# A change to a kernel

A Trainium2 kernel in Tile for eight cores. Each change is traced through the code before it is run; then its result is given, and at the end why.

## The inputs

From the reference program:

~~~python
D_MODEL = 1024
BATCH = 1
SEQ = 512
DEPTH = 2
N_MIXERS = 2
DN_HEADS = 8
DN_HEAD_DIM = 128
DN_INNER = DN_HEADS * DN_HEAD_DIM
DN_CONV = 4
DN_CHUNK = 64
DN_IN_COLS = 4 * DN_INNER + 2 * DN_HEADS
CV_WIDTH = 31
MEM_LEN = 256
XA_HEADS = 4
XA_HEAD_DIM = D_MODEL // XA_HEADS
D_FF = 4 * D_MODEL
N_DN_LAYERS = (DEPTH + 1) // 2
N_CV_LAYERS = DEPTH // 2
RMS_EPS = 1e-6
LN_EPS = 1e-5
kernel_name = "hybrid_deltanet_conformer_xattn_trunk"
~~~

The reference program's inputs, by name, type and shape, before any split over the cores:

~~~text
x: bfloat16 [1, 512, 1024]
mem: bfloat16 [1, 256, 1024]
dn_norm: bfloat16 [1, 1024]
dn_w_in: bfloat16 [1, 1024, 4112]
dn_w_conv: bfloat16 [1, 4, 3072]
dn_a_log: bfloat16 [1, 8]
dn_dt_bias: bfloat16 [1, 8]
dn_out_norm: bfloat16 [1, 128]
dn_w_out: bfloat16 [1, 1024, 1024]
cv_norm: bfloat16 [1, 1024]
cv_w_pw1: bfloat16 [1, 1024, 2048]
cv_b_pw1: bfloat16 [1, 2048]
cv_w_dw: bfloat16 [1, 31, 1024]
cv_b_dw: bfloat16 [1, 1024]
cv_ln_g: bfloat16 [1, 1024]
cv_ln_b: bfloat16 [1, 1024]
cv_w_pw2: bfloat16 [1, 1024, 1024]
cv_b_pw2: bfloat16 [1, 1024]
xa_norm: bfloat16 [2, 1024]
xa_mem_norm: bfloat16 [2, 1024]
xa_w_q: bfloat16 [2, 1024, 1024]
xa_w_kv: bfloat16 [2, 1024, 2048]
xa_w_o: bfloat16 [2, 1024, 1024]
mlp_norm: bfloat16 [2, 1024]
mlp_w_up: bfloat16 [2, 1024, 4096]
mlp_w_down: bfloat16 [2, 4096, 1024]
final_norm: bfloat16 [1024]
~~~

## The kernel

This version passes the check below.

~~~python
from concourse import bass, mybir
F16 = mybir.dt.float16
BF = mybir.dt.bfloat16
F32 = mybir.dt.float32
AF = mybir.ActivationFunctionType
OP = mybir.AluOpType
AX = mybir.AxisListType
GROUPS = [list(range(8))]
C8 = ("core_a", "core_b", "hbm")
P = 128
def input_shard_spec():
    return {
        "dn_a_log": (None, C8),
        "dn_dt_bias": (None, C8),
        "dn_w_out": (None, None, C8),
        "cv_norm": (None, C8),
        "cv_w_dw": (None, None, C8),
        "cv_b_dw": (None, C8),
        "cv_ln_g": (None, C8),
        "cv_ln_b": (None, C8),
        "cv_w_pw2": (None, None, C8),
        "cv_b_pw2": (None, C8),
        "xa_w_o": (None, None, C8),
        "mlp_norm": (None, C8),
        "mlp_w_up": (None, None, C8),
        "mlp_w_down": (None, C8, None),
        "final_norm": (C8,),
    }
def kernel(tc, ins, outs):
    nc = tc.nc
    out = outs[0]
    V, G, T = nc.vector, nc.gpsimd, nc.tensor
    class Act:
        def __init__(self):
            self.load, self.seen = None, []
        def _dep(self, a, b):
            tc.add_manual_dep(a.ins, b.ins.name, mybir.DependencyInfo(mybir.DependencyClass.NoSync, mybir.DependencyReason.DATA), reason="table order")
        def preload(self, name):
            i = nc.scalar.preload_act_table_set(name)
            for s in self.seen:
                self._dep(i, s)
            self.load, self.seen = i, []
        def activation(self, *a, **k):
            i = nc.scalar.activation(*a, **k)
            if a[2] in (AF.Ln, AF.Exp, AF.Silu, AF.Tanh):
                self._dep(i, self.load)
                self.seen.append(i)
            return i
        def copy(self, *a, **k):
            return nc.scalar.copy(*a, **k)
    A = Act()
    A.preload("natural_log_exp_and_others")
    pid = nc.partition_id()
    head = pid // 2
    MM = 0.131
    XCH = 3.0
    import contextlib
    es = contextlib.ExitStack()
    with es:
        W = es.enter_context(tc.sbuf_pool(name="W", bufs=1))
        R = es.enter_context(tc.sbuf_pool(name="R", bufs=2))
        R1 = es.enter_context(tc.sbuf_pool(name="R1", bufs=1))
        X = es.enter_context(tc.sbuf_pool(name="X", bufs=1))
        TF = es.enter_context(tc.sbuf_pool(name="TF", bufs=12))
        TH = es.enter_context(tc.sbuf_pool(name="TH", bufs=4))
        PP = es.enter_context(tc.psum_pool(name="PP", bufs=8))
        EN = mybir.EngineType
        es.enter_context(tc.manual_schedule(engines={EN.SP}))
        KB = 1024
        def ps(shape=(P, 512), dt=F32):
            return PP.tile(list(shape), dt, name="ps")
        def tf():
            return TF.tile([P, 256], F32, name="tf")
        def th(dt):
            return TH.tile([P, 256], dt, name="th")
        def hxt(h):
            return R.tile([P, 2080], F16, name=f"hx{h}")
        def rx8(t):
            return t[:, 0:2048].rearrange("p (r f) -> p r f", r=8)
        def bc(ap, n):
            return ap.unsqueeze(1).broadcast_to([ap.shape[0], n, ap.shape[1]])
        def kp(ap):
            return ap.rearrange("(k p) f -> p k f", p=P)
        def w(shape, dt, name):
            return W.tile(shape, dt, name=name)
        d = w
        def sl(t):
            return slice(t * P, (t + 1) * P)
        HS = [slice(0, 256), slice(256, 512)]
        dma = nc.sync.dma_start
        xr = X.tile([P, 4, 1024], BF, name="xr", offset=0)
        xh = X.tile([P, 8, 512], F16, name="xh", offset=8 * KB)
        win = X.tile([P, 4, 8, P], BF, name="win", offset=16 * KB)
        memr = X.tile([P, 2, 1024], BF, name="memr", offset=24 * KB)
        rows = w([P, P], BF, "rows")
        rows2 = w([P, P], BF, "rows2")
        V.memset(rows[:], 0.0)
        V.memset(rows2[:], 0.0)
        rp = {}
        cnt = [0, 0]
        def row(which, name, ap, n):
            c = cnt[which]
            rp[name] = (which, c)
            dma(out=(rows, rows2)[which][c:c + n, :], in_=ap)
            cnt[which] += n
        def r128(ap):
            return ap.rearrange("l (k p) -> (l k) p", p=P)
        wba = w([P, 8, 2], BF, "wba")
        sc2 = w([P, 2], BF, "sc2")
        w_in = ins["dn_w_in"][0]
        def load_x(t):
            dma(out=xr[:, t, :], in_=ins["x"][0, t * P:(t + 1) * P, :])
        def load_in(j):
            dma(out=win[:, j], in_=kp(w_in[:, bass.ds(pid * P + 1024 * j, P)]))
        load_x(0)
        row(0, "dng", r128(ins["dn_norm"][:, :]), 8)
        load_x(1)
        for j in (1, 0):
            row(0, f"conv{j}", ins["dn_w_conv"][0, :, bass.ds(pid * P + 1024 * j, P)], 4)
        load_in(1)
        row(0, "conv2", ins["dn_w_conv"][0, :, bass.ds(pid * P + 2048, P)], 4)
        for j in range(2):
            dma(out=wba[:, :, j:j + 1], in_=kp(w_in[:, bass.ds(pid + 4096 + 8 * j, 1)]))
        load_x(2)
        dma(out=sc2[:, 0:1], in_=ins["dn_dt_bias"][0:1, 0:1].broadcast_to([P, 1]))
        load_x(3)
        dma(out=sc2[:, 1:2], in_=ins["dn_a_log"][0:1, 0:1].broadcast_to([P, 1]))
        load_in(2)
        row(1, "dno", ins["dn_out_norm"][:, :], 1)
        row(1, "xag", r128(ins["xa_norm"][:, :]), 16)
        row(1, "memg", r128(ins["xa_mem_norm"][:, :]), 16)
        load_in(0)
        row(1, "mlpg", ins["mlp_norm"][:, :], 2)
        row(1, "cvg", ins["cv_norm"][:, :], 1)
        row(1, "b1a", ins["cv_b_pw1"][0:1, bass.ds(pid * P, P)], 1)
        load_in(3)
        row(1, "b1g", ins["cv_b_pw1"][0:1, bass.ds(pid * P + 1024, P)], 1)
        row(1, "dw", ins["cv_w_dw"][0], 31)
        row(1, "bdw", ins["cv_b_dw"][:, :], 1)
        dma(out=memr[:], in_=ins["mem"][0].rearrange("(t p) f -> p t f", p=P))
        row(1, "lng", ins["cv_ln_g"][:, :], 1)
        row(1, "lnb", ins["cv_ln_b"][:, :], 1)
        row(1, "b2", ins["cv_b_pw2"][:, :], 1)
        wkv, wq, wo, wup, wdn = {}, {}, {}, {}, {}
        def load_xa(l):
            wkv[l] = w([P, 2, 8, 256], BF, "wkv")
            for j in range(2):
                dma(out=wkv[l][:, j], in_=kp(ins["xa_w_kv"][l][:, bass.ds(head * 256 + 1024 * j, 256)]))
                if j == 0:
                    wq[l] = w([P, 8, 256], BF, "wq")
                    dma(out=wq[l][:], in_=kp(ins["xa_w_q"][l][:, bass.ds(head * 256, 256)]))
        def load_o(l, **at):
            wo[l] = (X if at else W).tile([P, 8, P], BF, name=f"wo{l}", **at)
            dma(out=wo[l][:], in_=kp(ins["xa_w_o"][l]))
        def load_mlp(l, *at):
            wup[l] = X.tile([P, 8, 512], BF, name=f"wup{l}", offset=at[0]) if at else w([P, 8, 512], BF, f"wup{l}")
            dma(out=wup[l][:], in_=kp(ins["mlp_w_up"][l]))
            wdn[l] = X.tile([P, 4, 1024], BF, name=f"wdn{l}", offset=at[1]) if at else w([P, 4, 1024], BF, f"wdn{l}")
            dma(out=wdn[l][:], in_=kp(ins["mlp_w_down"][l]))
        load_xa(0)
        xc = w([P, 4, P], BF, "xc")
        dma(out=xc[:], in_=ins["x"][0, :, bass.ds(pid * P, P)].rearrange("(t p) f -> p t f", p=P))
        wout = w([P, 8, P], BF, "wout")
        dma(out=wout[:], in_=kp(ins["dn_w_out"][0]))
        load_o(0)
        load_mlp(0)
        fnb = w([P, P], BF, "fnb")
        dma(out=fnb[:], in_=ins["final_norm"][:].unsqueeze(0).broadcast_to([P, P]))
        def blockdiag(tile, b):
            G.memset(tile[:], 1.0)
            n = P // b
            t3 = tile[:].rearrange("p (n b) -> p n b", b=b)
            G.affine_select(out=t3, in_=t3, pattern=[[-b, n], [0, b]], compare_op=OP.is_ge, fill=0.0, base=0, channel_multiplier=1)
            G.affine_select(out=t3, in_=t3, pattern=[[b, n], [0, b]], compare_op=OP.is_ge, fill=0.0, base=b - 1, channel_multiplier=-1)
        idb = w([P, P], BF, "idb")
        G.memset(idb[:], 1.0)
        G.affine_select(out=idb[:], in_=idb[:], pattern=[[-1, P]], compare_op=OP.is_equal, fill=0.0, base=0, channel_multiplier=1)
        id16 = w([P, P], F16, "id16")
        V.tensor_copy(out=id16[:], in_=idb[:])
        idf = w([P, P], F32, "idf")
        V.tensor_copy(out=idf[:], in_=idb[:])
        onesb = w([P, P], BF, "onesb")
        V.memset(onesb[:], 1.0)
        onesf = w([P, P], F32, "onesf")
        V.memset(onesf[:], 1.0)
        onesk = w([8, P], F32, "onesk")
        V.memset(onesk[:], 1.0 / 1024)
        cst = w([P, 4], F32, "cst")
        V.memset(cst[:, 0:1], 1e-6)
        V.memset(cst[:, 1:2], 1e-5)
        V.memset(cst[:, 2:3], -2.772588722239781)
        V.memset(cst[:, 3:4], -0.5 * 4.852030263919617)
        e6, e5, ln16, qsc = (cst[:, i:i + 1] for i in range(4))
        triu = d([P, P], F32, "triu")
        G.memset(triu[:], 1.0)
        G.affine_select(out=triu[:], in_=triu[:], pattern=[[1, P]], compare_op=OP.is_ge, fill=0.0, base=0, channel_multiplier=-1)
        madd = d([P, P], F32, "madd")
        G.memset(madd[:], 0.0)
        G.affine_select(out=madd[:], in_=madd[:], pattern=[[1, P]], compare_op=OP.is_ge, fill=-1e30, base=0, channel_multiplier=-1)
        lvl = {}
        prev = id16
        for b in (2, 4, 8, 16, 32, 64, 128):
            bd = d([P, P], F16, f"bd{b}")
            if b < 128:
                blockdiag(bd, b)
            else:
                G.memset(bd[:], 1.0)
            m = d([P, P], F16, f"lv{b}")
            G.tensor_tensor(out=m[:], in0=bd[:], in1=prev[:], op=OP.subtract)
            lvl[b // 2] = m
            prev = bd
        upad = w([P, 32 + 512], F16, "upad")
        V.memset(upad[:, 0:32], 0.0)
        pre = [d([P, 516], F16, f"pre{j}") for j in range(3)]
        for j in range(3):
            V.memset(pre[j][:, 0:4], 0.0)
        vpar = nc.vector.partition_id() % 2
        ppar = nc.tensor.partition_id() % 2
        prms = []
        def params(rw_):
            pt = ps((P, P), BF)
            T.transpose(pt[:, :], rw_[:, :], idb[:])
            prm = w([P, P], F32, f"prm{len(prms)}")
            V.tensor_copy(out=prm[:], in_=pt[:])
            prms.append(prm)
        def col(name, i=0, n=1):
            which, c = rp[name]
            return prms[which][:, c + i:c + i + n]
        scf = w([P, 2], F32, "scf")
        nal = d([P, 1], F32, "nal")
        hres = w([P, 512], F32, "hres")
        cdiag = d([P, 12, P], BF, "cdiag")
        ddiag = w([P, 31, P], BF, "ddiag")
        dn = [{}, {}]
        def t2(h, dt, name):
            dn[h][name] = d([P, 256], dt, f"{name}{h}")
            return dn[h][name]
        def v2(ap):
            return ap[:].rearrange("p (t f) -> p t f", f=P)
        def xpart(h):
            ssx = d([P, 2], F32, f"ssx{h}")
            for i in range(2):
                t = 2 * h + i
                pk = ps((P, 1024), BF)
                for k in range(8):
                    T.transpose(pk[:, sl(k)], xr[:, t, sl(k)], idb[:])
                if t == 0:
                    params(rows)
                jk = R1.tile([P, 8, 256], F16, name="part0")
                if t != 1:
                    A.activation(jk[:, 0:4, :], xr[:, t, :].rearrange("p (a b) -> p a b", a=4), AF.Square, accum_out=ssx[:, i:i + 1])
                else:
                    V.scalar_tensor_tensor(out=jk[:, 0:4, :], in0=xr[:, t, :].rearrange("p (a b) -> p a b", a=4), scalar=1.0, in1=xr[:, t, :].rearrange("p (a b) -> p a b", a=4), op0=OP.mult, op1=OP.mult, accum_out=ssx[:, i:i + 1])
                V.tensor_tensor(out=xh[:, 0:5, sl(t)], in0=pk[:, 0:640].rearrange("p (k f) -> p k f", f=P), in1=col("dng", 0, 5).unsqueeze(2).broadcast_to([P, 5, P]), op=OP.mult)
                for k in range(5, 8):
                    A.activation(xh[:, k, sl(t)], pk[:, sl(k)], AF.Copy, scale=col("dng", k))
                yield 0.7, 0.8
            psx = ps((P, 256))
            for i in range(2):
                T.matmul(psx[:, sl(i)], lhsT=ssx[:, i:i + 1].broadcast_to([P, P]), rhs=idf[:], start=True, stop=True)
            rx = t2(h, F32, "rx")
            A.activation(rx[:], psx[:], AF.Ln, bias=e6, scale=1.0 / 1024)
            A.activation(rx[:], rx[:], AF.Exp, scale=-0.5)
            rxc = d([P, 2], F32, f"rxc{h}")
            A.activation(rxc[:], ssx[:], AF.Ln, bias=e6, scale=1.0 / 1024)
            A.activation(rxc[:], rxc[:], AF.Exp, scale=-0.5)
            dn[h]["rxc"] = rxc
            yield 0.5, 0.5, f"x{h}"
        def proj_in(h, j):
            pj = ps((P, 256))
            for k in range(8):
                T.matmul(pj[:], lhsT=win[:, j, k, :], rhs=xh[:, k, HS[h]], start=(k == 0), stop=(k == 7))
            return pj
        def conv_silu(h, j, nm, dt):
            pj = proj_in(h, j)
            if h == 0:
                for i in range(4):
                    V.tensor_scalar(out=cdiag[:, 4 * j + i, :], in0=idb[:], scalar1=col(f"conv{j}", i), scalar2=None, op0=OP.mult)
            V.tensor_tensor(out=pre[j][:, 4 + 256 * h:260 + 256 * h], in0=pj[:], in1=dn[h]["rx"][:], op=OP.mult)
            yield 8 * MM, 0.7
            pc = ps((P, 256))
            for i in range(4):
                T.matmul(pc[:], lhsT=cdiag[:, 4 * j + i, :], rhs=pre[j][:, 1 + i + 256 * h:257 + i + 256 * h], start=(i == 0), stop=(i == 3))
            yield 4 * MM, 0.2
            sg = tf()
            V.tensor_scalar(out=sg[:], in0=pc[:], scalar1=-40.0, scalar2=None, op0=OP.max)
            sigm(sg)
            o = dn[h][nm] = tf() if dt == F32 else t2(h, dt, nm)
            V.tensor_tensor(out=o[:], in0=pc[:], in1=sg[:], op=OP.mult)
            yield 0, 2.2
        def sigm(sg):
            A.activation(sg[:], sg[:], AF.Exp, scale=-1.0)
            A.activation(sg[:], sg[:], AF.Ln, bias=1.0)
            A.activation(sg[:], sg[:], AF.Exp, scale=-1.0)
        def l2(h, nm, bias, E):
            src = dn[h][nm]
            sq = th(BF)
            A.activation(sq[:], src[:], AF.Square)
            yield 0, 0.4
            p = ps((P, 256))
            T.matmul(p[:], lhsT=onesb[:], rhs=sq[:], start=True, stop=True)
            r = tf()
            A.activation(r[:], p[:], AF.Ln, bias=e6)
            if bias is None:
                A.activation(r[:], r[:], AF.Exp, scale=-0.5)
            else:
                A.activation(r[:], r[:], AF.Exp, scale=-0.5, bias=bias)
            n = t2(h, F16, nm + "n")
            E.tensor_tensor(out=n[:], in0=src[:], in1=r[:], op=OP.mult)
            yield MM, 1.3
        def gates(h):
            D_ = dn[h]
            yield f"x{h}"
            if h == 0:
                V.tensor_copy(out=scf[:], in_=sc2[:])
                A.activation(nal[:], scf[:, 1:2], AF.Exp)
            pab = ps((P, 2, 2))
            for i in range(2):
                for k in range(8):
                    T.matmul(pab[:, i, :], lhsT=xh[:, k, sl(2 * h + i)], rhs=wba[:, k, :], start=(k == 0), stop=(k == 7))
            ab = d([P, 2, 2], F32, f"ab{h}")
            V.tensor_tensor(out=ab[:], in0=pab[:], in1=D_["rxc"][:].unsqueeze(2).broadcast_to([P, 2, 2]), op=OP.mult)
            sp, sp2, g_, ncol = (d([P, 2], F32, f"{n}{h}") for n in ("sp", "sp2", "g_", "ncol"))
            beta = d([P, 2], F32, f"beta{h}")
            A.activation(sp[:], ab[:, :, 1], AF.Abs, bias=scf[:, 0:1])
            V.tensor_scalar(out=beta[:], in0=ab[:, :, 0], scalar1=-80.0, scalar2=None, op0=OP.max)
            A.activation(sp[:], sp[:], AF.Exp, scale=-1.0)
            A.activation(sp[:], sp[:], AF.Ln, bias=1.0)
            A.activation(beta[:], beta[:], AF.Exp, scale=-1.0)
            V.tensor_scalar(out=sp2[:], in0=ab[:, :, 1], scalar1=scf[:, 0:1], scalar2=0.0, op0=OP.add, op1=OP.max)
            V.tensor_tensor(out=sp[:], in0=sp[:], in1=sp2[:], op=OP.add)
            V.tensor_scalar(out=g_[:], in0=sp[:], scalar1=nal[:], scalar2=-1.0, op0=OP.mult, op1=OP.mult)
            V.tensor_scalar(out=beta[:], in0=beta[:], scalar1=1.0, scalar2=None, op0=OP.add)
            V.reciprocal(out=beta[:], in_=beta[:])
            yield 0.8, 2.0
            pgb = ps((P, 256))
            for i in range(2):
                T.matmul(pgb[:, sl(i)], lhsT=g_[:, i:i + 1].broadcast_to([P, P]), rhs=triu[:], start=True, stop=True)
            pgc = ps((P, 2))
            T.matmul(pgc[:], lhsT=triu[:], rhs=g_[:], start=True, stop=True)
            pbb = ps((P, 256))
            for i in range(2):
                T.matmul(pbb[:, sl(i)], lhsT=beta[:, i:i + 1].broadcast_to([P, P]), rhs=idf[:], start=True, stop=True)
            V.tensor_scalar(out=ncol[:], in0=pgc[:], scalar1=-1.0, scalar2=None, op0=OP.mult)
            E_ = tf()
            V.tensor_tensor(out=v2(E_), in0=v2(pgb), in1=bc(madd[:], 2), op=OP.add)
            dT = t2(h, F16, "dT")
            for i in range(2):
                A.activation(dT[:, sl(i)], E_[:, sl(i)], AF.Exp, bias=ncol[:, i:i + 1])
            dTb = t2(h, F16, "dTb")
            V.scalar_tensor_tensor(out=dTb[:], in0=pbb[:], scalar=-1.0, in1=dT[:], op0=OP.mult, op1=OP.mult)
            egc = t2(h, F32, "egc")
            A.activation(egc[:], pgb[:], AF.Exp)
            eg = d([P, 6], F32, f"eg{h}")
            A.activation(eg[:, 0:2], ncol[:], AF.Exp, scale=-1.0)
            V.tensor_tensor(out=eg[:, 2:4], in0=v2(pgb)[:, :, 127], in1=ncol[:], op=OP.add)
            A.activation(eg[:, 2:4], eg[:, 2:4], AF.Exp)
            V.scalar_tensor_tensor(out=eg[:, 4:6], in0=eg[:, 0:2], scalar=-1.0, in1=beta[:], op0=OP.mult, op1=OP.mult)
            D_["eg"], D_["beta"] = eg, beta
            yield 1.4, 1.2, f"g{h}"
        def qside(h):
            yield f"x{h}"
            yield from conv_silu(h, 0, "q", F32)
            yield from l2(h, "q", qsc, G)
            yield f"kn{h}"
            qd = t2(h, F16, "qd")
            G.tensor_tensor(out=qd[:], in0=dn[h]["qn"][:], in1=dn[h]["egc"][:], op=OP.mult)
            pai = ps((P, 256))
            for i in range(2):
                T.matmul(pai[:, sl(i)], lhsT=dn[h]["kn"][:, sl(i)], rhs=dn[h]["qn"][:, sl(i)], start=True, stop=True)
            ai = t2(h, F16, "ai")
            V.tensor_tensor(out=ai[:], in0=pai[:], in1=dn[h]["dT"][:], op=OP.mult)
            yield 0.2, 0.6, f"q{h}"
        def kside(h):
            yield f"kn{h}"
            yield f"g{h}"
            eg = dn[h]["eg"]
            pkt = ps((P, 256), F16)
            for i in range(2):
                T.transpose(pkt[:, sl(i)], dn[h]["kn"][:, sl(i)], id16[:])
            kgT, kdT = t2(h, F16, "kgT"), t2(h, F16, "kdT")
            for i in range(2):
                A.activation(kgT[:, sl(i)], pkt[:, sl(i)], AF.Copy, scale=eg[:, 4 + i:5 + i])
                V.tensor_scalar(out=kdT[:, sl(i)], in0=pkt[:, sl(i)], scalar1=eg[:, 2 + i:3 + i], scalar2=None, op0=OP.mult)
            yield 0.2, 0.8, f"kg{h}"
        def vside(h):
            yield f"x{h}"
            yield from conv_silu(h, 2, "v", F16)
            yield f"g{h}"
            pvt = ps((P, 256), F16)
            for i in range(2):
                T.transpose(pvt[:, sl(i)], dn[h]["v"][:, sl(i)], id16[:])
            vbT = t2(h, F16, "vbT")
            for i in range(2):
                V.tensor_scalar(out=vbT[:, sl(i)], in0=pvt[:, sl(i)], scalar1=dn[h]["beta"][:, i:i + 1], scalar2=None, op0=OP.mult)
            yield 0.2, 0.8, f"v{h}"
        def zside(h):
            yield f"x{h}"
            pz = proj_in(h, 3)
            zr = tf()
            V.tensor_tensor(out=zr[:], in0=pz[:], in1=dn[h]["rx"][:], op=OP.mult)
            sg = tf()
            G.tensor_scalar(out=sg[:], in0=zr[:], scalar1=-40.0, scalar2=0.0, op0=OP.max, op1=OP.add)
            sigm(sg)
            zs = t2(h, F32, "zs")
            G.tensor_tensor(out=zs[:], in0=zr[:], in1=sg[:], op=OP.mult)
            yield 8 * MM, 2.5, f"z{h}"
        state = {}
        def delta(h):
            D_ = dn[h]
            yield from xpart(h)
            yield from conv_silu(h, 1, "k", F32)
            yield from l2(h, "k", None, V)
            yield 0, 0, f"kn{h}"
            yield f"g{h}"
            kn = D_["kn"]
            pU = ps((P, 256))
            for i in range(2):
                T.matmul(pU[:, sl(i)], lhsT=kn[:, sl(i)], rhs=kn[:, sl(i)], start=True, stop=True)
            U = t2(h, F16, "U")
            V.tensor_tensor(out=U[:], in0=pU[:], in1=D_["dTb"][:], op=OP.mult)
            Fs = {}
            for b in (1, 2, 4, 8, 16, 32, 64):
                f = t2(h, F16, f"F{b}_")
                (V if b in (1, 2) else G).tensor_tensor(out=v2(f), in0=v2(U), in1=bc(lvl[b][:], 2), op=OP.mult)
                Fs[b] = f
            def pairs(nm):
                return [[d([P, P], F16, f"{nm}{j}_{2 * h + i}") for i in range(2)] for j in range(2)]
            def evac(i, out, p):
                if i == 0:
                    V.tensor_copy(out=out[:], in_=p[:])
                else:
                    A.copy(out[:], p[:])
            Z, TT, Vt = pairs("Z"), pairs("T"), pairs("V")
            for i in range(2):
                V.tensor_tensor(out=Z[0][i][:], in0=id16[:], in1=Fs[1][:, sl(i)], op=OP.add)
            yield 0.2, 1.3
            for i in range(2):
                p = ps((P, P), F16)
                T.transpose(p[:], Z[0][i][:], id16[:])
                evac(i, TT[0][i], p)
            yield 0.15, 0.5
            cur = 0
            for b in (2, 4, 8, 16, 32, 64):
                nx = 1 - cur
                for i in range(2):
                    p = ps((P, P))
                    T.matmul(p[:], lhsT=id16[:], rhs=id16[:], start=True, stop=False)
                    T.matmul(p[:], lhsT=Fs[b][:, sl(i)], rhs=TT[cur][i][:], start=False, stop=True)
                    evac(i, Vt[cur][i], p)
                yield 0.28, 0.5
                for i in range(2):
                    p = ps((P, P))
                    T.matmul(p[:], lhsT=Vt[cur][i][:], rhs=Z[cur][i][:], start=True, stop=True)
                    if b < 64:
                        p2 = ps((P, P))
                        T.matmul(p2[:], lhsT=Z[cur][i][:], rhs=Vt[cur][i][:], start=True, stop=True)
                        evac(i, TT[nx][i], p2)
                    evac(i, Z[nx][i], p)
                yield 0.28, 0.65
                cur = nx
            Zf = Z[cur]
            yield f"kg{h}"
            yield f"v{h}"
            wT = [d([P, P], F16, f"wT{h}{i}") for i in range(2)]
            for i in range(2):
                p = ps((P, P))
                T.matmul(p[:], lhsT=D_["kgT"][:, sl(i)], rhs=Zf[i][:], start=True, stop=True)
                A.copy(wT[i][:], p[:])
            po = ps((P, 256))
            for i in range(2):
                t = 2 * h + i
                pv = ps((P, P))
                T.matmul(pv[:], lhsT=Zf[i][:], rhs=D_["vbT"][:, sl(i)], start=True, stop=(t == 0))
                if i == 0 and t > 0:
                    yield 0.3, 0
                    yield "S1"
                if t > 0:
                    S16, Sf = state["S"]
                    T.matmul(pv[:], lhsT=wT[i][:], rhs=S16[:], start=False, stop=True)
                vn = d([P, P], F16, f"vn{t}")
                V.tensor_copy(out=vn[:], in_=pv[:])
                if i == 0:
                    yield f"q{h}"
                if t > 0:
                    T.matmul(po[:, sl(i)], lhsT=S16[:], rhs=D_["qd"][:, sl(i)], start=True, stop=False)
                yield 0.2, 0.45
                if t < 3:
                    pS = ps((P, P))
                    T.matmul(pS[:], lhsT=D_["kdT"][:, sl(i)], rhs=vn[:], start=True, stop=True)
                    S16n = d([P, P], F16, f"S16_{t}")
                    Sn = d([P, P], F32, f"S_{t}")
                    if t == 0:
                        V.tensor_copy(out=S16n[:], in_=pS[:])
                        A.copy(Sn[:], pS[:])
                    else:
                        gl = D_["egc"][:, i * P + 127:i * P + 128]
                        V.scalar_tensor_tensor(out=S16n[:], in0=Sf[:], scalar=gl, in1=pS[:], op0=OP.mult, op1=OP.add)
                        V.scalar_tensor_tensor(out=Sn[:], in0=Sf[:], scalar=gl, in1=pS[:], op0=OP.mult, op1=OP.add)
                    state["S"] = (S16n, Sn)
                T.matmul(po[:, sl(i)], lhsT=vn[:], rhs=D_["ai"][:, sl(i)], start=(t == 0), stop=True)
                yield 0.2, 0.45, f"S{t}"
            osq = th(BF)
            A.activation(osq[:], po[:], AF.Square)
            yield f"z{h}"
            oz = tf()
            V.scalar_tensor_tensor(out=oz[:], in0=po[:], scalar=col("dno"), in1=D_["zs"][:], op0=OP.mult, op1=OP.mult)
            yield 0, 0.5
            pq = ps((P, 256))
            T.matmul(pq[:], lhsT=onesb[:], rhs=osq[:], start=True, stop=True)
            ro = tf()
            A.activation(ro[:], pq[:], AF.Ln, bias=e6, scale=1.0 / 128)
            A.activation(ro[:], ro[:], AF.Exp, scale=-0.5)
            og = R.tile([P, 256], F16, name=f"pay{h}")
            V.tensor_tensor(out=og[:], in0=oz[:], in1=ro[:], op=OP.mult)
            D_["og"] = og
        KA, VM = {}, {}
        mm = {}
        def memprep():
            ssm = d([P, 2], F32, "ssm")
            for t in range(2):
                jk = R1.tile([P, 8, 256], F16, name="part0")
                V.scalar_tensor_tensor(out=jk[:, 4:8, :], in0=memr[:, t, :].rearrange("p (a b) -> p a b", a=4), scalar=1.0, in1=memr[:, t, :].rearrange("p (a b) -> p a b", a=4), op0=OP.mult, op1=OP.mult, accum_out=ssm[:, t:t + 1])
                yield 0, 1.2
            rmc = w([P, 2], F32, "rmc")
            A.activation(rmc[:], ssm[:], AF.Ln, bias=e6, scale=1.0 / 1024)
            A.activation(rmc[:], rmc[:], AF.Exp, scale=-0.5)
            yield 0, 0.6
            pm = ps((P, 256))
            for t in range(2):
                T.matmul(pm[:, sl(t)], lhsT=rmc[:, t:t + 1].broadcast_to([P, P]), rhs=idf[:], start=True, stop=True)
            rmb = w([P, 256], F32, "rmb")
            V.tensor_copy(out=rmb[:], in_=pm[:])
            memT = w([P, 8, 256], BF, "memT")
            mm.update(rmc=rmc, rmb=rmb, memT=memT)
            yield 0.5, 0
            for k in range(0, 8, 2):
                pk = ps((P, 2, 256), BF)
                for kk in range(2):
                    for t in range(2):
                        T.transpose(pk[:, kk, sl(t)], memr[:, t, (k + kk) * P:(k + kk + 1) * P], idb[:])
                A.copy(memT[:, k:k + 2, :], pk[:])
                yield 0.3, 0.3
        def memside(l):
            if l == 0:
                yield from memprep()
            mn = w([P, 8, 256], F16, "mn")
            for k in range(8):
                G.tensor_scalar(out=mn[:, k, :], in0=mm["memT"][:, k, :], scalar1=col("memg", 8 * l + k), scalar2=1.0, op0=OP.mult, op1=OP.mult)
            wqT = X.tile([P, 2, 1024], BF, name=f"wqT{l}", offset=24 * KB)
            for j in range(2):
                p = ps((P, 1024), BF)
                for k in range(8):
                    T.transpose(p[:, sl(k)], wq[l][:, k, sl(j)], idb[:])
                for i in range(2):
                    (V.tensor_copy if i else A.copy)(wqT[:, j, i * 512:(i + 1) * 512], p[:, i * 512:(i + 1) * 512])
                yield 0.6, 0.3
            KT = w([P, 2, 256], F16, "KT")
            for j in range(2):
                p = ps((P, 256))
                for k in range(8):
                    T.matmul(p[:], lhsT=wkv[l][:, 0, k, sl(j)], rhs=mn[:, k, :], start=(k == 0), stop=(k == 7))
                V.tensor_tensor(out=KT[:, j, :], in0=p[:], in1=mm["rmb"][:], op=OP.mult)
                yield 8 * MM, 0.3
            Vm = w([P, 2, 256], F16, f"Vm{l}")
            Am = w([P, 8, 256], F16, f"Am{l}")
            KA[l], VM[l] = Am, Vm
            for m in range(2):
                p = ps((P, 256))
                for k in range(8):
                    T.matmul(p[:], lhsT=mn[:, k, sl(m)], rhs=wkv[l][:, 1, k, :], start=(k == 0), stop=(k == 7))
                A.activation(Vm[:, m, :], p[:], AF.Copy, scale=mm["rmc"][:, m:m + 1])
                yield 8 * MM, 0.3
            for k in range(8):
                p = ps((P, 256))
                for j in range(2):
                    T.matmul(p[:], lhsT=wqT[:, j, sl(k)], rhs=KT[:, j, :], start=(j == 0), stop=(j == 1))
                if k % 2:
                    V.tensor_scalar(out=Am[:, k, :], in0=p[:], scalar1=col("xag", 8 * l + k), scalar2=None, op0=OP.mult)
                else:
                    A.activation(Am[:, k, :], p[:], AF.Copy, scale=col("xag", 8 * l + k))
                yield 2 * MM, 0.3
            yield 0, 0.3, f"mem{l}"
        def memory():
            yield 0, 9.0
            params(rows2)
            hr = ps((P, 512), BF)
            for t in range(4):
                T.transpose(hr[:, sl(t)], xc[:, t, :], idb[:])
            V.tensor_copy(out=hres[:], in_=hr[:])
            yield 0.3, 0.5, "hres"
            yield from memside(0)
            for j in range(31):
                G.tensor_scalar(out=ddiag[:, j, :], in0=idb[:], scalar1=col("dw", j), scalar2=1.0, op0=OP.mult, op1=OP.mult)
            yield "xa1"
            yield from memside(1)
        late = {}
        def loads():
            yield "x0"
            yield "x1"
            for n in ("k", "q", "v", "z", "g"):
                for h in range(2):
                    yield f"{n}{h}" if n != "k" else f"kn{h}"
            load_mlp(1, 0, 8 * KB)
            late["pw1"] = pw1 = X.tile([P, 2, 8, P], BF, name="pw1", offset=16 * KB)
            for j in range(2):
                dma(out=pw1[:, j], in_=kp(ins["cv_w_pw1"][0][:, bass.ds(pid * P + 1024 * j, P)]))
            late["pw2"] = pw2 = X.tile([P, 8, P], BF, name="pw2", offset=20 * KB)
            dma(out=pw2[:], in_=kp(ins["cv_w_pw2"][0]))
            load_o(1, offset=22 * KB)
            yield 0, 0, "loads"
            yield "mem0"
            load_xa(1)
            yield 0, 6.0, "xa1"
        def exchange(h, parts):
            with tc.collective(replica_groups=GROUPS, shared_outs=[p[0] for p in parts], sems=len(parts), stream=f"s{h}") as cc:
                incs = []
                for i, (dst, src, kind, pat) in enumerate(parts):
                    incs.append(cc.remote_dma_broadcast_einops(dst, src, remote_sem=cc.sems[i], **{kind: pat}))
                for i, (dst, src, kind, pat) in enumerate(parts):
                    cc.wait_inc(cc.sems[i], incs[i], acquire=[dst])
        AGP = "R p f -> S p R f"
        A2AP = "R p S f -> S p R f"
        ROWP = "R p f -> S (R p) f"
        def gather(h, src):
            dst = rx8(hxt(h))
            exchange(h, [(dst, src, "repeat", AGP)])
            return dst
        def half(h):
            hv = hres[:, HS[h]]
            def proj(src, wt, pair=False):
                p = ps((P, 256))
                for k in range(8):
                    if pair:
                        rhs = src.rearrange("p r (j t) -> p r j t", j=2)[:, 2 * (k // 2):2 * (k // 2) + 2, k % 2, :]
                    else:
                        rhs = src[:, k, :]
                    T.matmul(p[:], lhsT=wt[:, k, :], rhs=rhs, start=(k == 0), stop=(k == 7))
                return p
            def send(p, base, gain=None, scaled=None):
                pay = R.tile([P, 256], F16, name=f"pay{h}")
                if gain is None:
                    V.tensor_tensor(out=pay[:], in0=p[:], in1=base, op=OP.add)
                else:
                    V.scalar_tensor_tensor(out=pay[:], in0=p[:], scalar=gain, in1=scaled, op0=OP.mult, op1=OP.add)
                V.tensor_tensor(out=hv, in0=p[:], in1=base, op=OP.add)
                sq = th(BF)
                A.activation(sq[:], hv, AF.Square)
                yield 0, 1.1
                pr = ps((1, 256))
                T.matmul(pr[:], lhsT=onesb[:, 0:1], rhs=sq[:], start=True, stop=True)
                rw = R1.tile([1, 512], F32, name=f"rw{h}")
                A.copy(rw[:, 0:256], pr[:])
                hx = rx8(hxt(h))
                rr = R1.tile([8, 512], F32, name=f"rr{h}")
                exchange(h, [(hx, pay[:], "repeat", AGP), (rr[:, 0:256], rw[:, 0:256], "repeat", ROWP)])
                st["hx"], st["rr"] = hx, rr
                yield MM, 2.3
            def rbc(rr):
                p = ps((P, 256))
                T.matmul(p[:], lhsT=onesf[0:8, :], rhs=rr[:, 0:256], start=True, stop=True)
                r = tf()
                A.activation(r[:], p[:], AF.Ln, bias=e6, scale=1.0 / 1024)
                A.activation(r[:], r[:], AF.Exp, scale=-0.5)
                return r
            def scaled_res(gain):
                t = R1.tile([P, 256], F32, name=f"hg{h}")
                V.tensor_scalar(out=t[:], in0=hv, scalar1=gain, scalar2=None, op0=OP.mult)
                return t
            def xattn(l):
                hx, rr = st["hx"], st["rr"]
                p = ps((P, 256))
                for k in range(8):
                    T.matmul(p[:], lhsT=hx[:, k, bass.ds(ppar * P, P)], rhs=KA[l][:, k, :], start=(k == 0), stop=(k == 7))
                rsel = R1.tile([8, P], F32, name=f"rsel{h}")
                V.tensor_copy(out=rsel[:], in_=rr[:, bass.ds(vpar * P, P)])
                p2 = ps((P, 1))
                T.matmul(p2[:], lhsT=rsel[:], rhs=onesf[0:8, 0:1], start=True, stop=True)
                rs = R1.tile([P, 4], F32, name=f"rs{h}")
                A.activation(rs[:, 0:1], p2[:], AF.Ln, bias=e6, scale=1.0 / 1024)
                A.activation(rs[:, 0:1], rs[:, 0:1], AF.Exp, scale=-0.5, bias=ln16)
                V.reduce_max(out=rs[:, 1:2], in_=p[:], axis=AX.X)
                V.tensor_scalar(out=rs[:, 2:3], in0=rs[:, 1:2], scalar1=rs[:, 0:1], scalar2=-1.0, op0=OP.mult, op1=OP.mult)
                pe = R1.tile([P, 256], F16, name=f"pe{h}")
                A.activation(pe[:], p[:], AF.Exp, scale=rs[:, 0:1], bias=rs[:, 2:3], accum_out=rs[:, 3:4])
                iv = R1.tile([P, 1], F32, name=f"iv{h}")
                V.reciprocal(out=iv[:], in_=rs[:, 3:4])
                dg = R1.tile([P, P], F16, name=f"dg{h}")
                V.tensor_scalar(out=dg[:], in0=id16[:], scalar1=iv[:], scalar2=None, op0=OP.mult)
                yield 8 * MM + 0.1, 2.2
                ptr = ps((P, 256))
                for m in range(2):
                    T.matmul(ptr[:, sl(m)], lhsT=pe[:, sl(m)], rhs=dg[:], start=True, stop=True)
                pT_ = R1.tile([P, 256], F16, name=f"pT{h}")
                V.tensor_copy(out=pT_[:], in_=ptr[:])
                hg = scaled_res(col("mlpg", l))
                yield MM, 0.7
                po_ = ps((P, 256))
                for j in range(2):
                    for m in range(2):
                        T.matmul(po_[:, sl(j)], lhsT=VM[l][:, m, sl(j)], rhs=pT_[:, sl(m)], start=(m == 0), stop=(m == 1))
                po16 = R.tile([P, 256], F16, name=f"pay{h}")
                A.copy(po16[:], po_[:])
                ao = gather(h, po16[:])
                yield 2 * MM, XCH
                p = proj(ao, wo[l], pair=True)
                yield 8 * MM, 0.2
                yield from send(p, hv, col("mlpg", l), hg[:])
            def up(l):
                hx, rr = st["hx"], st["rr"]
                mid = R1.tile([P, 4, 256], F16, name=f"mid{h}")
                rb = None
                for m2 in range(2):
                    p = ps((P, 2, 256))
                    for mm in range(2):
                        m = 2 * m2 + mm
                        for k in range(8):
                            T.matmul(p[:, mm, :], lhsT=wup[l][:, k, sl(m)], rhs=hx[:, k, :], start=(k == 0), stop=(k == 7))
                        if rb is None:
                            rb = rbc(rr)
                    ur = R1.tile([P, 2, 256], F32, name=f"ur{h}")
                    V.scalar_tensor_tensor(out=ur[:], in0=p[:], scalar=0.0, in1=bc(rb[:], 2), op0=OP.max, op1=OP.mult)
                    A.activation(mid[:, 2 * m2:2 * m2 + 2, :], ur[:], AF.Square)
                    yield 16 * MM + 0.3, 0
                return mid
            def mlp(l, gain):
                mid = yield from up(l)
                part = R1.tile([P, 8, 256], F16, name=f"part{h}")
                for f2 in range(4):
                    p = ps((P, 2, 256))
                    for ff in range(2):
                        f = 2 * f2 + ff
                        for k in range(4):
                            T.matmul(p[:, ff, :], lhsT=wdn[l][:, k, sl(f)], rhs=mid[:, k, :], start=(k == 0), stop=(k == 3))
                    if f2 % 2 == 0:
                        V.tensor_copy(out=part[:, 2 * f2:2 * f2 + 2, :], in_=p[:])
                    else:
                        A.copy(part[:, 2 * f2:2 * f2 + 2, :], p[:])
                    if f2 < 3:
                        yield 8 * MM, 0
                hg = scaled_res(gain)
                x8 = rx8(hxt(h))
                exchange(h, [(x8, part[:], "rearrange", A2AP)])
                yield 8 * MM, XCH + 0.5
                p = proj_sum(x8)
                yield 8 * MM, 0.2
                yield from send(p, hv, gain, hg[:])
            def proj_sum(x8):
                p = ps((P, 256))
                for k in range(8):
                    T.matmul(p[:], lhsT=id16[:], rhs=x8[:, k, :], start=(k == 0), stop=(k == 7))
                return p
            def conv():
                pw1, pw2 = late["pw1"], late["pw2"]
                hx, rr = st["hx"], st["rr"]
                pgt = ps((P, 256))
                for k in range(8):
                    T.matmul(pgt[:], lhsT=pw1[:, 1, k, :], rhs=hx[:, k, :], start=(k == 0), stop=(k == 7))
                rb = rbc(rr)
                sg = tf()
                V.tensor_tensor(out=sg[:], in0=pgt[:], in1=rb[:], op=OP.mult)
                V.tensor_scalar(out=sg[:], in0=sg[:], scalar1=col("b1g"), scalar2=-40.0, op0=OP.add, op1=OP.max)
                sigm(sg)
                pa = ps((P, 256))
                for k in range(8):
                    T.matmul(pa[:], lhsT=pw1[:, 0, k, :], rhs=hx[:, k, :], start=(k == 0), stop=(k == 7))
                ta = tf()
                V.tensor_tensor(out=ta[:], in0=pa[:], in1=rb[:], op=OP.mult)
                V.scalar_tensor_tensor(out=upad[:, 32 + 256 * h:288 + 256 * h], in0=ta[:], scalar=col("b1a"), in1=sg[:], op0=OP.add, op1=OP.mult)
                hb = R1.tile([P, 256], F32, name=f"hg{h}")
                V.tensor_scalar(out=hb[:], in0=hv, scalar1=col("b2"), scalar2=None, op0=OP.add)
                yield 16 * MM + 0.5, 2.2
                pc = ps((P, 256))
                for j in range(31):
                    T.matmul(pc[:], lhsT=ddiag[:, j, :], rhs=upad[:, 2 + j + 256 * h:258 + j + 256 * h], start=(j == 0), stop=(j == 30))
                c16 = th(F16)
                V.tensor_scalar(out=c16[:], in0=pc[:], scalar1=col("bdw"), scalar2=None, op0=OP.add)
                csq = th(BF)
                A.activation(csq[:], pc[:], AF.Square, bias=col("bdw"))
                yield 31 * MM, 0.7
                pst = ps((1, 512))
                T.matmul(pst[:, 0:256], lhsT=onesb[:, 0:1], rhs=c16[:], start=True, stop=True)
                T.matmul(pst[:, 256:512], lhsT=onesb[:, 0:1], rhs=csq[:], start=True, stop=True)
                rw = R1.tile([1, 512], F32, name=f"rw{h}")
                A.copy(rw[:], pst[:])
                rr2 = R1.tile([8, 512], F32, name=f"rr{h}")
                exchange(h, [(rr2[:], rw[:], "repeat", ROWP)])
                yield 2 * MM, 2.2
                p = ps()
                T.matmul(p[:], lhsT=onesk[0:8, :], rhs=rr2[:], start=True, stop=True)
                va = tf()
                A.activation(va[:], p[:, 0:256], AF.Square)
                mu = tf()
                V.tensor_scalar(out=mu[:], in0=p[:, 0:256], scalar1=col("bdw"), scalar2=None, op0=OP.subtract)
                V.tensor_tensor(out=va[:], in0=p[:, 256:512], in1=va[:], op=OP.subtract)
                V.tensor_scalar(out=va[:], in0=va[:], scalar1=0.0, scalar2=None, op0=OP.max)
                A.activation(va[:], va[:], AF.Ln, bias=e5)
                A.activation(va[:], va[:], AF.Exp, scale=-0.5)
                xc_ = tf()
                V.tensor_tensor(out=xc_[:], in0=pc[:], in1=mu[:], op=OP.subtract)
                V.tensor_tensor(out=xc_[:], in0=xc_[:], in1=va[:], op=OP.mult)
                V.tensor_scalar(out=xc_[:], in0=xc_[:], scalar1=col("lng"), scalar2=col("lnb"), op0=OP.mult, op1=OP.add)
                sg = tf()
                V.tensor_scalar(out=sg[:], in0=xc_[:], scalar1=-40.0, scalar2=None, op0=OP.max)
                sigm(sg)
                y = R.tile([P, 256], F16, name=f"pay{h}")
                V.tensor_tensor(out=y[:], in0=xc_[:], in1=sg[:], op=OP.mult)
                yy = gather(h, y[:])
                yield 8 * MM, 4.0 + XCH
                p = proj(yy, pw2)
                yield 8 * MM, 0.2
                yield from send(p, hb[:])
            def last_mlp(l):
                mid = yield from up(l)
                part = R1.tile([P, 8, 256], F16, name=f"part{h}")
                pv4 = part[:].rearrange("p (a s) (t f) -> p a s t f", a=2, t=2)
                for t in range(2):
                    for a in range(2):
                        p = ps()
                        for k in range(4):
                            T.matmul(p[:], lhsT=mid[:, k, sl(t)], rhs=wdn[l][:, k, a * 512:(a + 1) * 512], start=(k == 0), stop=(k == 3))
                        (V.tensor_copy if a == 0 else A.copy)(pv4[:, a, :, t, :], p[:].rearrange("p (s f) -> p s f", f=P))
                        if (t, a) != (1, 1):
                            yield 8 * MM, 0
                x8 = rx8(hxt(h))
                exchange(h, [(x8, part[:], "rearrange", A2AP)])
                p = ps((P, 2, P))
                yield 8 * MM, 1.0
                for t in range(2):
                    T.matmul(p[:, t, :], lhsT=hv[:, sl(t)], rhs=idf[:], start=(t == 0), stop=False)
                yield 8 * MM, XCH
                for t in range(2):
                    for k in range(8):
                        T.matmul(p[:, t, :], lhsT=id16[:], rhs=x8[:, k, sl(t)], start=False, stop=(t == 1 and k == 7))
                yf = R1.tile([P, 2, 65], F32, name=f"yf{h}")
                V.tensor_tensor(out=yf[:].bitcast(F16)[:, :, 0:P], in0=p[:], in1=bc(fnb[:], 2), op=OP.mult)
                jk = tf()[:].rearrange("p (t f) -> p t f", t=2)
                for t in range(2):
                    A.activation(jk[:, t, :], p[:, t, :], AF.Square, accum_out=yf[:, t, 64:65])
                fx = R.tile([P, 1040], F32, name=f"hx{h}")
                dst = fx[:].rearrange("p (r t f) -> p r t f", r=8, t=2)
                d16 = fx[:].bitcast(F16).rearrange("p (r t f) -> p r t f", r=8, t=2)
                exchange(h, [(dst.rearrange("p r t f -> p r (t f)"), yf[:].rearrange("p t f -> p (t f)"), "repeat", AGP)])
                yield 8 * MM, 4.0
                rf = R1.tile([P, 2], F32, name=f"rf{h}")
                V.tensor_reduce(out=rf[:], in_=dst[:, :, :, 64].rearrange("p r t -> p t r"), op=OP.add, axis=AX.X)
                A.activation(rf[:], rf[:], AF.Ln, bias=e6, scale=1.0 / 1024)
                A.activation(rf[:], rf[:], AF.Exp, scale=-0.5)
                yo = X.tile([P, 2, 8, P], BF, name=f"yo{h}", offset=(16 + 4 * h) * KB)
                V.tensor_scalar(out=yo[:, 0], in0=d16[:, :, 0, 0:P], scalar1=rf[:, 0:1], scalar2=None, op0=OP.mult)
                A.activation(yo[:, 1], d16[:, :, 1, 0:P], AF.Copy, scale=rf[:, 1:2])
                for t in range(2):
                    r0 = h * 256 + t * P
                    (nc.sync, nc.scalar)[t].dma_start(out=out[0, r0:r0 + P, :], in_=yo[:, t].rearrange("p r f -> p (r f)"))
            st = {}
            yield from delta(h)
            ao = gather(h, dn[h]["og"][:])
            yield 0, 1.5 + XCH
            yield "hres"
            p = proj(ao, wout)
            yield 8 * MM, 0.2
            yield from send(p, hv)
            yield "mem0"
            yield from xattn(0)
            yield from mlp(0, col("cvg"))
            yield "loads"
            yield from conv()
            yield "mem1"
            yield from xattn(1)
            yield from last_mlp(1)
        def merge(gens):
            ready, t = {i: 0.0 for i in range(len(gens))}, 0.0
            done, held = {}, {}
            while ready:
                t = max(t, min(ready.values()))
                i = min(i for i in ready if ready[i] <= t)
                try:
                    r = next(gens[i])
                except StopIteration:
                    del ready[i]
                    continue
                if isinstance(r, str):
                    if r in done:
                        ready[i] = max(t, done[r])
                    else:
                        held.setdefault(r, []).append(i)
                        del ready[i]
                    continue
                t += r[0]
                ready[i] = t + r[1]
                if len(r) > 2:
                    done[r[2]] = t + r[1]
                    for j in held.pop(r[2], []):
                        ready[j] = done[r[2]]
        h0, h1 = half(0), half(1)
        merge([h0, gates(0), kside(0), vside(0), qside(0), h1, gates(1), kside(1), vside(1), qside(1), zside(0), zside(1), loads(), memory()])
~~~

## The check

Each version is built for the chip and then run in the instruction-level simulator with its race detector on. The run must end, and the outputs must be finite and agree with the reference within bounds. A version can fail by a data race, a semaphore race, a deadlock, NaN or inf, wrong values, a read of memory that it has not written, or a refusal by the build. The simulator fills memory that was never written with NaN and refuses most reads of bytes that still belong to an earlier tile. Tile gives a tile its slot at its first write; tiles of one tag take their slots in the order in which the code first writes them, while other ready work may be reordered; a deadlock over slots is found when the kernel is built. The race detector takes semaphore waits and drains, with what follows from them, as order. Queue order serves between TensorE's matmuls and transposes, except in the row-tile case below; on another engine it does not order a compute instruction's write after an earlier compute instruction's read, whatever the distance. It also counts as data races, when nothing orders them, two engines on one PSUM bank and 32-partition quadrant, reads included; two matmuls from different row tiles of one tiling mode into one bank and quadrant; and two Pool instructions in which different Q7 cores both read or both write the same 16 partitions, the cores being counted from each operand's start partition. A wait on an engine's compute instruction covers its earlier compute instructions. Most reads of SBUF or PSUM bytes last written under another tensor's name are refused, padding included.

## Change 1, to the kernel above

~~~diff
--- before.py
+++ after.py
@@ -400,7 +400,7 @@
             zr = tf()
             V.tensor_tensor(out=zr[:], in0=pz[:], in1=dn[h]["rx"][:], op=OP.mult)
             sg = tf()
-            G.tensor_scalar(out=sg[:], in0=zr[:], scalar1=-40.0, scalar2=0.0, op0=OP.max, op1=OP.add)
+            V.tensor_scalar(out=sg[:], in0=zr[:], scalar1=-40.0, scalar2=None, op0=OP.max)
             sigm(sg)
             zs = t2(h, F32, "zs")
             G.tensor_tensor(out=zs[:], in0=zr[:], in1=sg[:], op=OP.mult)
@@ -546,7 +546,7 @@
                 yield from memprep()
             mn = w([P, 8, 256], F16, "mn")
             for k in range(8):
-                G.tensor_scalar(out=mn[:, k, :], in0=mm["memT"][:, k, :], scalar1=col("memg", 8 * l + k), scalar2=1.0, op0=OP.mult, op1=OP.mult)
+                V.tensor_scalar(out=mn[:, k, :], in0=mm["memT"][:, k, :], scalar1=col("memg", 8 * l + k), scalar2=None, op0=OP.mult)
             wqT = X.tile([P, 2, 1024], BF, name=f"wqT{l}", offset=24 * KB)
             for j in range(2):
                 p = ps((P, 1024), BF)
@@ -591,7 +591,11 @@
             yield 0.3, 0.5, "hres"
             yield from memside(0)
             for j in range(31):
-                G.tensor_scalar(out=ddiag[:, j, :], in0=idb[:], scalar1=col("dw", j), scalar2=1.0, op0=OP.mult, op1=OP.mult)
+                if j % 3 == 2:
+                    A.activation(ddiag[:, j, :], idb[:], AF.Copy, scale=col("dw", j))
+                else:
+                    V.tensor_scalar(out=ddiag[:, j, :], in0=idb[:], scalar1=col("dw", j), scalar2=None, op0=OP.mult)
+                yield 0, 0.5
             yield "xa1"
             yield from memside(1)
         late = {}
~~~

### Trace

1. Hunks in order.
 - `zside`: the clamp of `zr` into `sg` (tag `tf`) moves from Pool to VectorE, with `scalar2=None`.
 - `memside`: the eight writes of `mn[:, k, :]` (256 columns, F16) move to VectorE, with scalar `col("memg", ...)`.
 - `memory`: the 31 writes of `ddiag[:, j, :]` go to ScalarE for j = 2, 5, ..., 29, otherwise to VectorE, and `yield 0, 0.5` now follows each j. No semaphore or PSUM bank is named.

2. `zside`: is the new operand legal? SBUF F32 in and out with an immediate, and max(x, -40)+0 equals max(x, -40). `zr` is still first written before `sg`, so the `tf` order is unchanged. Tile supplies the waits into `sigm`. Closed.

3. `mn`: BF16 in, an F32 `[P,1]` pointer, F16 out, all SBUF. The Trainium skill's VectorE page allows a pointer scalar at its own dtype. `prms[1]` comes from `params(rows2)` earlier in `memory`. The second `mn` (one slot) follows the matmuls that read the first in code order. Closed.

4. `ddiag` values: Copy with a per-partition scale gives idb·dw, and `AF.Copy` is outside the table list in `Act.activation`. Values hold; each j is written once.

5. Does the new yield alter who traces first? The reader is `conv`: `lhsT=ddiag[:, j, :]` for j = 0..30. Its guards are `yield "loads"` and, earlier, `"mem0"`. `mem0` is announced at the end of `memside(0)`, before the ddiag loop. No string names ddiag; `mem1` comes only after `conv`. Formerly the 31 writes were one uninterrupted step; now `merge` decides, with `memory` at index 13, the last choice in `min(i ...)`.

6. `merge` run by hand up to `mem0`. `memory` first runs at t=1.4 and is ready at 10.4, but the delta work keeps it out until about 24.2. memprep ends near 32; wqT, KT, Vm and Am follow; `mem0` is done at about 45.7. h0 reaches `"mem0"` near 42.85 and is held. h1 is still waiting on its `og` gather, ready at 47.5. `loads` was announced near 30.6, so it will not hold h0.

7. From 45.7, counting turns of `memory` (one j each):
 - h0 xattn step to 46.86; turns at 46.86 and 47.36. h1 `proj` to 48.55; turns at 48.55, 49.05, 49.55. Five.
 - h0 waits for its gather until 53.24; turns at 50.24 to 52.24. Ten.
 - h1 xattn to 53.43, h0 `proj` to 54.48, then h0's send and the rest of h1's xattn; turns at 54.48, 54.98, 55.48, 55.98, 56.72, 57.22, 57.72. Seventeen.
 - h0 `mlp` from 58.21: two `up` steps of 2.4 and four of 1.05, each with delay 0 until the last, so index 0 wins until 67.2. No turn.
 - h1 `proj` and send; turns at 68.25, 68.75, 69.25, 69.75, 70.25. Twenty-two.
 - h0 `proj_sum` to 71.75; one turn. Twenty-three.
 - h1's `up` starts at 71.98 and its steps have delay 0, so index 5 beats 13. h0 inserts its send and, at about 76.9, the first `conv` step to 79.5 (ready 81.7). h1's down steps run to 82.65, where h0 is picked for the second `conv` step.

8. At that pick, j = 0..22 are written. The matmul loop quotes all of 0..30, so j = 23..30 are traced as reads before any write. Is the margin rounding? Eight missing turns need about four free microseconds, whereas the halves occupy the clock from 71.98 to 82.65. Rounding moves a turn or two, not eight.

9. Could Tile repair the order? It derives dependencies from traced accesses, so the late ddiag writes become writes after reads and are ordered behind the matmuls. `ddiag` is a `W` tile (bufs=1) written once, with no memset, so the bytes hold the initial fill.

10. Remaining places: `memside(1)` is delayed, but `"mem1"` guards `xattn(1)`; `"xa1"` is only reached later. Neither faults.

11. Weighing: the clamp and `mn` moves hold. The certain fault on every schedule is the first half's depthwise convolution reading ddiag diagonals 23 to 30 before they are written. It should be reported as a read of unwritten memory, ahead of the NaN that would follow in the convolution sum.

Verdict before the run: it reads memory that it has not written, or goes out of bounds (chance of passing: 5 in 100).

### Result

The version read memory that it had not written, or went out of bounds.

~~~text
concourse.bass_interp.WorkerFailure: Worker process crashed during simulation: 1 (exit code 1), 2 (exit code 1), 3 (exit code 1), 4 (exit code 1), 5 (exit code 1), 6 (exit code 1), 7 (exit code 1), 8 (exit code 1)
Worker 1 raised RuntimeError: Attempt to read data for sbuf tensor ddiag_263 (id: 53) accessed memory that's uninitialized
(The other workers' errors are in this exception's `raised`, and on stderr.)
~~~

## Trying a fix

Steps 5 and 8 found this fault: `ddiag_263` in the message is the tile `ddiag`, refused as uninitialized on workers 1 to 8. A repair can announce the finished table and hold both halves before `conv`; the added `yield 0, 0.5` can then stay.

~~~diff
--- before.py
+++ after.py
@@ -597,4 +597,5 @@
                     V.tensor_scalar(out=ddiag[:, j, :], in0=idb[:], scalar1=col("dw", j), scalar2=None, op0=OP.mult)
                 yield 0, 0.5
+            yield 0, 0, "ddiag"
             yield "xa1"
             yield from memside(1)
@@ -869,4 +870,5 @@
             yield from mlp(0, col("cvg"))
             yield "loads"
+            yield "ddiag"
             yield from conv()
             yield "mem1"
~~~

All 31 writes are now traced before either half reads `ddiag`, so each read gets its dependency. No cycle of names arises: `memory` needs only `"xa1"` from `loads`, and `loads` needs neither half's `conv`. The new risk is slots: `memside(1)` is traced later, between the steps of `conv`, whose `pc` keeps one of the eight `ps` slots across yields. The matrices of `memory` release theirs without `pc`, so a deadlock is unlikely. Chance of passing: 88 in 100.

The patched version passed the check.

The run confirms that the `ddiag` refusal is gone and that no slot deadlock or race takes its place; it does not try either hunk alone, and the patched version was not run on a chip. The patch cures the fault and keeps the whole change. It gives up tracing `conv`'s first step early, though that step does not read `ddiag`; a wait just before the 31 matmuls would also do.

## Why change 1 failed

Tile derives dependencies from the order in which accesses are traced, so a write traced after a read is never ordered before it; that rule is Tile's own. Before the change, all 31 Pool writes were traced in one uninterrupted step of `memory`, which `merge` could not split. On a chip, the matmuls would take stale SBUF bytes as diagonals and give wrong numbers (not run).

The trace in hindsight. The forecast and its cause are right. Steps 7 and 8 decided it: the recount of `merge` gives the same running totals of 5, 10, 17, 22 and 23 turns, and the second `conv` step at 82.63 with j = 23 to 30 missing.

Apart from roundings of about 0.02, step 6's "announced near 30.6" is off: `q1` is done at 30.11 and `loads` runs at 30.29, so the true time is 30.29. The conclusion there, that `loads` does not hold h0, stands.

The uninitialized read agrees with step 9. The message prints that refusal for worker 1 alone; of workers 2 to 8 it says only that they crashed, so "on workers 1 to 8" in the section on the fix says more than is printed. The message names no matmul or j, so that diagonals 23 to 30 were the unwritten ones is likely, by the recount. The patched version's pass supports the missing wait as the cause.

To carry over. When a yield is added inside a loop of writes in a hand-merged generator schedule, check that each reader is still traced after the last write it needs; a wait on a name announced after that write makes it certain, whatever the delays.
